# A change to a kernel

A Trainium2 kernel in raw Bass. Each change is traced through the code before it is run; then its result is given, and at the end why.

## The inputs

From the reference program:

~~~python
D_MODEL = 2048
BATCH = 1
SEQ = 256
DEPTH = 2
N_META = 16
HEAD_DIM = 64
SSM_WIDTH = D_MODEL // 2
SSM_GROUP = 16
SSM_GROUPS = SSM_WIDTH // SSM_GROUP
SSM_STATE = 64
FOX_WIDTH = D_MODEL // 4
FOX_HEADS = FOX_WIDTH // HEAD_DIM
DSA_WIDTH = D_MODEL - SSM_WIDTH - FOX_WIDTH
DSA_HEADS = DSA_WIDTH // HEAD_DIM
KV_RANK = D_MODEL // 16
IDX_HEADS = 16
IDX_DIM = 64
TOPK_MAX = 256
ROPE_THETA = 500000.0
ROT_DIM = HEAD_DIM // 4
D_FF = 11 * D_MODEL // 4
CONV_WIDTH = 3
Q_BLOCK = 128
LN_EPS = 1e-5
RMS_EPS = 1e-6
NEG_INF = -1e30
DT_MIN = 0.001
DT_MAX = 0.1
ALPHA = (2.0 * DEPTH) ** 0.25
BETA = (8.0 * DEPTH) ** -0.25
IN_SPLITS = (SSM_WIDTH, FOX_WIDTH, FOX_WIDTH, FOX_WIDTH, FOX_HEADS, DSA_WIDTH, KV_RANK,
             IDX_HEADS * IDX_DIM, IDX_DIM, IDX_HEADS)
IN_WIDTH = sum(IN_SPLITS)
SPLIT_POINTS = tuple(int(s) for s in np.cumsum(IN_SPLITS)[:-1])
GROUP_SPLIT_POINTS = (SSM_WIDTH, SSM_WIDTH + FOX_WIDTH)
kernel_name = 'hybrid_s5_fox_dsa_trunk'
~~~

The reference program's inputs, by name, type and shape:

~~~text
x: float32 [1, 256, 2048]
meta_tokens: float32 [16, 2048]
ln_in_g: float32 [2048]
ln_in_b: float32 [2048]
w_in: float32 [2, 2048, 4312]
ssm_lam_re: float32 [2, 64, 64]
ssm_lam_im: float32 [2, 64, 64]
ssm_log_dt: float32 [2, 64]
ssm_b_re: float32 [2, 64, 64, 16]
ssm_b_im: float32 [2, 64, 64, 16]
ssm_c_re: float32 [2, 64, 16, 64]
ssm_c_im: float32 [2, 64, 16, 64]
ssm_d: float32 [2, 1024]
ssm_glu_w: float32 [2, 1024, 1024]
ssm_glu_b: float32 [2, 1024]
fox_f_bias: float32 [2, 8]
kv_norm_g: float32 [2, 128]
w_kv_up: float32 [2, 128, 1024]
mix_norm_g: float32 [2, 2048]
w_out: float32 [2, 2048, 2048]
ln1_g: float32 [2, 2048]
ln1_b: float32 [2, 2048]
w_up: float32 [2, 2048, 11264]
conv_w: float32 [2, 3, 11264]
conv_b: float32 [2, 11264]
w_down: float32 [2, 5632, 2048]
ln2_g: float32 [2, 2048]
ln2_b: float32 [2, 2048]
~~~

## The kernel

This version passes the check below. Parts that the changes do not touch are left out, as marked.

~~~python
from contextlib import ExitStack
import concourse.bass as bass
import numpy as np
from concourse import mybir
F32 = mybir.dt.float32
F32R = mybir.dt.float32r
ALU = mybir.AluOpType
ACT = mybir.ActivationFunctionType
AX_X = mybir.AxisListType.X
P = 128
D_MODEL, SEQ, N_META, DEPTH = 2048, 256, 16, 2
NT = SEQ + N_META
# ... lines 13 to 16 left out
IDX_HEADS = 16
TOPK = min(256, SEQ // 4)
D_FF = 11 * D_MODEL // 4
ALPHA = (2.0 * DEPTH) ** 0.25
# ... lines 21 to 27 left out
DT = D_MODEL // P
FT = D_FF // P
UT = SSM_W // P
ST = SSM_W // GROUP * STATE // P
MASK_T = 96
QT = [(s, min(MASK_T, NT - s)) for s in range(0, NT, MASK_T)]
NQ = len(QT)
# ... lines 35 to 41 stand in the diff
SPLIT_PER_LAYER = sum(PHASES[p][0] * PHASES[p][1] for p in SPLIT)
def first_block(layer, phase):
    names = list(PHASES)
    return layer * BLOCKS_PER_LAYER + sum(PHASES[n][0] * PHASES[n][1] for n in names[:names.index(phase)])
def first_group(layer, phase):
    names = list(PHASES)[1:]
    return layer * GROUPS_PER_LAYER + sum(PHASES[n][0] for n in names[:names.index(phase)])
# ... lines 49 to 55 left out
CH = 4
NJ = NT // CH
PW = CH + 1
TILES_IN = 2 * PHASES["in"][0]
BLOCKS_IN = 2 * TILES_IN
WIDE = 4
# ... lines 62 to 68 left out
    return sum(b for _, b in IN_ORDER[0:max(n, 0)])
# ... lines 70 to 73 left out
KV_STEPS = {11: (0, 1), 12: (2, 3), 13: (4, 5), 14: (6, 7)}
GATE_STEP = 8
SIDE = [("rope", 0), ("ms", 0)] + [("rope", r) for r in range(1, 9)] + [("kv", t) for t in range(8)] + [("rope", r) for r in range(9, 13)]
# ... lines 77 to 83 stand in the diff
    kind, i = n // (HEADS * NQ), n % (HEADS * NQ)
    return kind, 2 * (i // (2 * NQ)) + i % 2, i % (2 * NQ) // 2
def index_unit(n):
# ... lines 87 to 89 left out
Y_BANKS = (2, 2, 2, 4, 5, 6)
# ... lines 91 to 109 left out
PARAM_COLS = _at
def hybrid_trunk(nc, x, stream, consts, params, ssm_b, ssm_c, w_kv, out):
    with ExitStack() as ctx:
        def sem(name):
            return ctx.enter_context(nc.semaphore(name))
        base = (nc.sbuf_base + 63) // 64 * 64
        cursor = {"at": base}
        def place(name, shape, dt=F32, at=None):
            size = 4 * int(np.prod(shape[1:]))
            where = cursor["at"] if at is None else at
            t = nc.alloc_sbuf_tensor_at(name, shape, dt, offset=where)
            if at is None:
                cursor["at"] += (size + 31) // 32 * 32
            return t, where + (size + 31) // 32 * 32
        h, _ = place("h", [P, DT, NT])
        x_lo, _ = place("x_lo", [P, DT, NT], F32R, at=base)
        raw, _ = place("raw", [P, SLOTS, KB, 2 * P])
        w_hi, _ = place("w_hi", [P, SLOTS, KB, 2 * P], F32R)
        par, _ = place("par", [P, PARAM_COLS])
        ones, _ = place("ones_p", [P, P])
        rstd, _ = place("rstd", [P, NT])
        low = cursor["at"]
        x_hi, e = place("x_hi", [P, DT, NT], F32R, at=low)
        high = e
        g_both, ffn_end = place("g_both", [P, 2, FT, NT], F32R, at=high)
        g_hi, g_lo = g_both[:, 0, :, :], g_both[:, 1, :, :]
        conv, e = place("conv", [P, 2, 2, NT], at=ffn_end)
        gate, e = place("gate", [P, 2, NT], at=e)
        prod, e = place("prod", [P, 2, NT], at=e)
# ... lines 139 to 145 stand in the diff
        sq_down, e = place("sq_down", [P, DT, NT], at=w_lo_end)
        assert e <= end, (e, end)
        proj, e = place("proj", [P, 36, NT], at=high)
        kv, e = place("kv", [P, 8, NT], at=e)
        y_lo = [place("gated_lo", [P, UT, NT], F32R, at=e)[0], place("attended_lo", [P, UT, NT], F32R, at=high)[0]]
        in_lo = [place("in_lo_a", [P, SLOTS // 2, KB, 2 * P], F32R, at=e)[0]]
# ... lines 152 to 161 left out
        sq_out, _ = place("sq_out", [P, DT, NT], at=mixer_end)
        v_tok, e = place("v_tok", [P, 2, NQ, 512], at=mixer_end)
        y_tok, e = place("y_tok", [P, 2, NQ, 512], at=e)
        gate_sq, _ = place("gate_sq", [P, UT, NT], at=e - UT * NT * 4)
        work, e2 = place("work", [P, 2, NQ, NT], at=e)
        probs, e2 = place("probs", [P, 3, NT], at=e2)
        pt, e2 = place("pt", [P, 2, NQ, MASK_T], at=e2)
        relu, e2 = place("relu", [P, 4, NT], at=e2)
# ... lines 170 to 199 left out
        ps = ctx.enter_context(nc.psum_tensor("ps", [P, 8, 512], F32))
# ... lines 201 to 203 left out
        def rope_tile(r):
            if r < 9:
                return proj[:, IQ0 + r - 1 if r else IK, :]
# ... lines 207 to 216 stand in the diff
            return gated_w[slot][:, :, :] if phase in ("late", "gated", "fox", "out") else w_lo[:, slot, :, :]
        def rope_bank(r):
            return side_bank("rope", r) if r < 13 else 2
        def param(name, at, n=1, rows=P):
            o = PARAM[name][0] + at
            return par[0:rows, o:o + n]
        w_loaded = [sem(f"w_loaded{s}") for s in range(SLOTS)]
        block_used = sem("block_used")
        hi_made, in_lo_made, lo_made = sem("hi_made"), sem("in_lo_made"), sem("lo_made")
        psum_free, in_read = sem("psum_free"), sem("in_read")
        x_loaded = [sem(f"x_loaded{c}") for c in range(4)]
# ... lines 228 to 234 stand in the diff
        turns_made, table_made, abs_made, zeroed = (sem(n) for n in ("turns_made", "table_made", "abs_made", "zeroed"))
        abp_made, abt_mm, abt_made, cap_made, k_mm, kexp_made, skip_made = (sem(n) for n in (
            "abp_made", "abt_mm", "abt_made", "cap_made", "k_mm", "kexp_made", "skip_made"))
        p_made, p_read, s_made, y_mm, y_read = (sem(n) for n in ("p_made", "p_read", "s_made", "y_mm", "y_read"))
        gelu_made, sig_made, glu_made, glu_sq, glu_ms, glu_sd, ymul = (sem(n) for n in (
            "gelu_made", "sig_made", "glu_made", "glu_sq", "glu_ms", "glu_sd", "ymul"))
        glu_summed = sem("glu_summed")
        rot_made, roped = sem("rot_made"), sem("roped")
        ckv_sq, ckv_ms, ckv_sd, ckv_normed, kv_mm, kv_made = (sem(n) for n in (
            "ckv_sq", "ckv_ms", "ckv_sd", "ckv_normed", "kv_mm", "kv_made"))
        f_neg, f_exp, f_ln, cum_made = sem("f_neg"), sem("f_exp"), sem("f_ln"), sem("cum_made")
        vt_made, v_made = sem("vt_made"), sem("v_made")
        iwt_made, iw_made = sem("iwt_made"), sem("iw_made")
        idx_mm, idx_relu, idx_used, bias_made = sem("idx_mm"), sem("idx_relu"), sem("idx_used"), sem("bias_made")
        score_made, max_made, prob_made, ptr_made, pt_made, o_made, den_made, o_read = (sem(n) for n in (
            "score_made", "max_made", "prob_made", "ptr_made", "pt_made", "o_made", "den_made", "o_read"))
        ysq, ysd, ynorm, yt_mm, yt_made = (sem(n) for n in ("ysq", "ysd", "ynorm", "yt_mm", "yt_made"))
        yhi_made, ylo_made = sem("yhi_made"), sem("ylo_made")
        cpar_made, conv_a, conv1_made, gate_made = sem("cpar_made"), sem("conv_a"), sem("conv1_made"), sem("gate_made")
        prod_made, ghi_made, g_made = sem("prod_made"), sem("ghi_made"), sem("g_made")
        dve_step = sem("dve_step")
        stored = sem("stored")
        block = ctx.enter_context(nc.Block())
        @block.sync
        def _(sp):
# ... lines 260 to 262 left out
            for b in range(SLOTS):
                sp.dma_start(raw[:, b, :, :], stream[b].rearrange("p (k m) -> p k m", k=KB)).then_inc(w_loaded[b], 16)
            for l in range(DEPTH):
                mixer, gates, ffn = (first_block(l, p) + SLOTS for p in ("in", "glu", "late"))
                end_at = min(first_block(l + 1, "in") + SLOTS, DEPTH * BLOCKS_PER_LAYER)
                for first, last, free, count in ((mixer, gates, in_lo_made, first_low(l, "in")),
                                                 (gates, ffn, block_used, gates - SLOTS),
                                                 (ffn, end_at, lo_made, first_low(l, "late"))):
                    with sp.Fori(0, (last - first) // SLOTS) as it:
                        for b in range(SLOTS):
                            src = stream[bass.ds(it * SLOTS + (first + b), 1), :, :].rearrange("a p (k m) -> p (a k) m", k=KB)
                            sp.wait_ge(free, it * SLOTS + (count + b + 1))
                            sp.dma_start(raw[:, b, :, :], src).then_inc(w_loaded[b], 16)
            for c in range(4):
                sp.wait_ge(h_made, CHUNKS * 2 * DEPTH + 2 * (c + 1))
# ... lines 278 to 280 left out
        def _(pool):
            nc.gpsimd.memset(ones[:, :], 1.0).then_inc(ones_made, 1)
            for l in range(DEPTH):
# ... lines 284 to 292 left out
                if l == DEPTH - 1:
                    nc.gpsimd.memset(proj[:, IQ0:IQ0 + 8, 0:LAST_T0[0]], 0.0).then_inc(zeroed, 1)
                    nc.gpsimd.memset(proj[:, FQ0:FQ0 + 8, 0:LAST_T0[0]], 0.0).then_inc(zeroed, 1)
        @block.tensor
        def _(pe):
            def query_t0(l):
                return LAST_T0[0] if l == DEPTH - 1 else 0
            def products(l, phase, rhs, ready, t0=0, wide=None):
# ... lines 301 to 307 stand in the diff
                            n = g * blocks + b
                            slot = (b0 + n) % SLOTS
                            pe.wait_ge(lo_made, it * (body * blocks) + (s0 + n + 1))
                            if wide:
                                wide_block(phase, slot, b, 2 * (g % 2), blocks * KB, wide, ready if g == 0 else None, t0)
# ... lines 313 to 319 stand in the diff
            def split_block(phase, slot, b, bank, tiles, rhs, ready=None, t0=0, part=range(KB)):
                lo_w = w_low(phase, slot)
                for kk in part:
                    k = b * KB + kk
                    if ready and k % 2 == 0:
                        pe.wait_ge(*ready(k))
                    hi, lo = (x[:, t0:NT] for x in rhs(k))
# ... lines 327 to 332 left out
                if KB - 1 in part:
                    mm.then_inc(block_used, 1)
            def wide_block(phase, slot, b, bank, tiles, both, ready, t0):
# ... lines 336 to 346 left out
                mm.then_inc(block_used, 1)
            def x_parts(k):
                return x_hi[:, k, :], x_lo[:, k, :]
            def first_norm_sums():
                for k in range(DT):
                    if k % 4 == 0:
                        pe.wait_ge(x_loaded[k // 4], 16)
                    mm = pe.matmul(ps[:, 4, 0:NT], ones[:, :], h[:, k, :], start=k == 0, stop=k == DT - 1)
                mm.then_inc(mean_made, 1)
                pe.wait_ge(sq_summed, 1)
                for k in range(2):
# ... lines 358 to 374 stand in the diff
                if l * UT + m:
                    pe.wait_ge(p_read, l * UT + m)
# ... lines 377 to 411 left out
            def in_blocks(l, blocks):
                for n in blocks:
                    t, b = IN_ORDER[n]
                    slot = (first_block(l, "in") + n) % SLOTS
                    if b == 0 and t < WIDE:
                        pe.wait_ge(psum_free, first_group(l, "glu") + 2)
# ... lines 418 to 421 left out
                    t0 = query_t0(l) if IQ0 <= t < IQ0 + 8 or FQ0 <= t < FQ0 + 4 else 0
# ... lines 423 to 430 left out
                    mm.then_inc(block_used, 1)
            def side_free(l, kind, n):
# ... lines 433 to 435 left out
                before, i = SIDE[at]
# ... lines 437 to 550 left out
            def gate_half(l, i):
                g, n, part = i // 4, i // 2, i % 2
# ... lines 553 to 575 left out
            for l in range(DEPTH):
                ln = 2 * l + 1
# ... lines 578 to 642 left out
                    fox_block(l, n)
                for q in range(NQ):
                    output_transposes(l, 1, q)
# ... lines 646 to 657 stand in the diff
            def cast(l, phase, n, loop=0):
                b = first_block(l, phase) + n
                slot = b % SLOTS
                act.wait_ge(w_loaded[slot], loop * (16 // SLOTS) + (b // SLOTS + 1) * 16)
                if b >= SLOTS:
                    act.wait_ge(block_used, loop + (b - SLOTS + 1))
                act.activation(w_hi[:, slot, :, :], raw[:, slot, :, :], ACT.Copy).then_inc(hi_made, 1)
            def layer_norm(n, gain, shift):
                if n == 0:
                    for c in range(4):
                        act.wait_ge(centered, c + 1)
                        act.activation(sq_first[:, 4 * c:4 * c + 4, :], h[:, 4 * c:4 * c + 4, :], ACT.Square).then_inc(squared, 1)
# ... lines 670 to 676 stand in the diff
                    act.wait_ge(scaled, CHUNKS * n + c + 1)
                    for k in range(2 * c, 2 * c + 2):
                        last = act.activation(h[:, k, :], h[:, k, :], ACT.Identity, bias=param(shift[0], shift[1] + k),
                                              scale=param(gain[0], gain[1] + k))
                    last.then_inc(h_made, 1)
# ... lines 682 to 691 stand in the diff
            layer_norm(0, ("ln_in_g", 0), ("ln_in_b", 0))
            for l in range(DEPTH):
                ln = 2 * l + 1
# ... lines 695 to 702 left out
                def read_tile(n):
                    t = IN_ORDER[n][0]
                    bank = t if t < WIDE else t % 2
                    act.wait_ge(block_used, first_block(l, "in") + n + 1)
# ... lines 707 to 732 left out
                def read_kernel(m):
                    act.wait_ge(k_mm, l * UT + m + 1)
                    for e in range(4):
                        rows = slice(32 * e, 32 * e + 32)
                        last = act.activation(kexp[rows, :, e, :], ps[rows, 6, 0:P].rearrange("p (k q) -> p k q", k=CH), ACT.Copy)
                    last.then_inc(kexp_made, 1)
# ... lines 739 to 835 left out
                for n in range(UNITS + 3):
# ... lines 837 to 844 left out
                    if n in (7, 15):
                        g = n // 8
                        act.wait_ge(block_used, first_block(l, "late") + 4 * (g + 1))
                        t = slice(LAST_T0[0] if l == DEPTH - 1 else 0, NT)
                        act.activation(proj[:, DQ0 + 2 * g:DQ0 + 2 * g + 2, t], ps[:, 0:2, t], ACT.Copy, scale=SCALE).then_inc(psum_free, 1)
# ... lines 850 to 883 left out
                for n in range(4, 8):
                    cast(l, "fox", n)
# ... lines 886 to 895 stand in the diff
                    conv_at = PARAM["conv"][0] + n * 8
                    if isinstance(i, int):
# ... lines 898 to 902 left out
                    act.wait_ge(block_used, i * 4 + (first_block(l, "up") + 4 * (g + 1)))
# ... lines 904 to 906 left out
                    act.wait_ge(psum_free, i + (first_group(l, "up") + g + 3))
# ... lines 908 to 915 left out
                for n in range(4):
                    cast(l, "up", 4 * (FT - 1) + n)
                convolve(FT - 2, 0)
                for n in range(4):
                    cast(l, "down", n)
                convolve(FT - 1, 1)
# ... lines 922 to 929 stand in the diff
                layer_norm(ln + 1, ("ln2_g", l * DT), ("ln2_b", l * DT))
# ... lines 931 to 936 stand in the diff
                return steps["n"]
            def after(n=None):
                dve.wait_ge(dve_step, steps["n"] if n is None else n)
            def spread(ap, n):
                return ap.unsqueeze(1).to_broadcast([ap.shape[0], n, ap.shape[1]])
            def low_part(l, phase, n, loop=0):
                b = first_block(l, phase) + n
                slot = b % SLOTS
                dve.wait_ge(hi_made, loop + (first_split(l, phase) + n + 1))
                dve.tensor_tensor(w_low(phase, slot), raw[:, slot, :, :], w_hi[:, slot, :, :].bitcast(F32),
                                  ALU.subtract).then_inc(in_lo_made if phase == "in" else lo_made, 1)
            def first_norm_stats():
                dve.wait_ge(mean_made, 1)
                for c in range(4):
                    h4 = h[:, 4 * c:4 * c + 4, :]
                    dve.scalar_tensor_tensor(out=h4, in0=spread(ps[:, 4, 0:NT], 4), scalar=-1.0 / D_MODEL, in1=h4,
                                             op0=ALU.mult, op1=ALU.add).then_inc(centered, 1)
                for c in range(1, 4):
                    dve.wait_ge(squared, c + 1)
                    if c > 1:
                        after()
# ... lines 958 to 984 stand in the diff
                    dve.wait_ge(mean_made, n + 1)
                    mark(dve.tensor_scalar(shift, ps[:, 5, 0:NT], -1.0 / D_MODEL, None, ALU.mult))
                    after()
                    mark(dve.tensor_tensor(shift_sq, shift, shift, ALU.mult))
# ... lines 989 to 1007 stand in the diff
                            after(unshifted[c // 2])
                        h2 = h[:, 2 * c:2 * c + 2, :]
                        dve.tensor_tensor(h2, h2, spread(rstd[:, :], 2), ALU.mult).then_inc(scaled, 1)
                    if n and c in (0, 2, 4):
                        unshifted.append(unshift(c // 2 + 1))
                    if low_parts and c in late_lows:
                        low_part(*low_parts, 4 - len(late_lows) + late_lows.index(c))
# ... lines 1015 to 1019 left out
            def residual(l, phase, g):
                blocks = PHASES[phase][1]
                bank = 0 if phase == "gated" else 2 * (g % 2)
                dve.wait_ge(block_used, first_block(l, phase) + blocks * (g + 1))
                t0 = LAST_T0[phase == "down"] if l == DEPTH - 1 else 0
                h2, t = h[:, 2 * g:2 * g + 2, :], slice(t0, NT)
                acc = ps[:, bank:bank + 2, t]
                if t0 and phase in ("gated", "down"):
                    mark(dve.tensor_scalar(h2[:, :, 0:t0], x_lo[:, 2 * g:2 * g + 2, 0:t0].bitcast(F32), ALPHA, None, ALU.mult))
# ... lines 1029 to 1060 stand in the diff
                    dve.wait_ge(table_made, n)
                mark(dve.tensor_tensor(turns[:, 0, :, :], angle[:, 4 * m:4 * m + 4, CH:PW].to_broadcast([P, 4, NJ]),
                                       spread(const("time")[:, NT // 2 - NJ // 2:NT // 2 + NJ // 2], 4), ALU.mult))
                dve.tensor_tensor(decay[:, :, :], mag[:, 4 * m:4 * m + 4, CH:PW].to_broadcast([P, 4, 2 * NJ]),
                                  spread(const("later"), 4), ALU.mult)
                after()
                mark(dve.tensor_scalar(turns[:, 1, :, :], turns[:, 0, :, :], ROUND, ROUND, ALU.add, ALU.subtract))
# ... lines 1068 to 1073 left out
            def input_terms(m):
# ... lines 1075 to 1078 left out
                for c in range(2):
                    last = dve.tensor_tensor(two[:, 4 * c:4 * c + 4, :, :], tripled(b_st[:, m, 1 - c, :, :], CH, 2),
                                             tripled(im[:, c, :, :], GROUP, 3), ALU.mult)
                mark(last)
            def input_powers(l, m):
# ... lines 1084 to 1088 left out
                for half in range(2):
                    rows = slice(64 * half, 64 * half + 64)
                    last = dve.tensor_tensor(
                        abp[rows, :, :, :, GROUP * half:GROUP * half + GROUP].rearrange("p s c e q -> p (c e) s q"),
                        terms[rows, 0, :, 0:CH, :], terms[rows, 1, :, 0:CH, :], ALU.subtract)
                last.then_inc(abp_made, 1)
            def output_terms(l, m):
# ... lines 1096 to 1098 left out
                for c in range(2):
                    last = dve.tensor_tensor(terms[:, 1, 4 * c:4 * c + 4, :, :], tripled(c_st[:, m, 1 - c, :, :], PW, 2),
                                             tripled(a_im[:, m, c, :, :], GROUP, 3), ALU.mult)
                mark(last)
            def output_powers(l, m):
# ... lines 1104 to 1107 left out
                for half in range(2):
                    rows = slice(64 * half, 64 * half + 64)
                    last = dve.tensor_tensor(
                        cap[rows, m % 2, :, :, :, GROUP * half:GROUP * half + GROUP].rearrange("p c e k q -> p (c e) k q"),
                        terms[rows, 0, :, :, :], terms[rows, 1, :, :, :], ALU.add)
                last.then_inc(cap_made, 1)
            def kernel_skip(l, m):
                n = l * UT + m
                dve.wait_ge(kexp_made, n + 1)
                dve.scalar_tensor_tensor(out=kexp[:, 0, :, :], in0=const("ident").rearrange("p (e q) -> p e q", e=4),
                                         scalar=param("d_skip", n), in1=kexp[:, 0, :, :], op0=ALU.mult, op1=ALU.add).then_inc(skip_made, 1)
            t1, t2, z = (rot[:, c, :, :, :] for c in range(3))
            spare = [t1, t2, z, states[:, :, :, :]]
            def turn_sums(l, m):
                n = l * UT + m
                sums = ps[:, 4:8, 0:2 * NJ].rearrange("p e (c j) -> p e c j", c=2)
# ... lines 1124 to 1146 left out
            for l in range(DEPTH):
                ln = 2 * l + 1
# ... lines 1149 to 1293 left out
                for q, (qs, qn) in enumerate(QT):
                    last = dve.tensor_scalar(iw_tok[0:qn, q, 0:24], ps[0:qn, 6, 32 * q:32 * q + 24], IDX_HEADS ** -0.5, None,
# ... lines 1296 to 1339 left out
                def sparse_bias():
# ... lines 1341 to 1344 left out
                    for q, (qs, qn) in enumerate(QT):
# ... lines 1346 to 1348 left out
                        last = dve.scalar_tensor_tensor(out=dsa_bias[0:qn, q, qs:qs + qn], in0=work[0:qn, 1, q, qs:qs + qn],
# ... lines 1350 to 1359 left out
                def output_read(kind, q):
# ... lines 1361 to 1363 left out
                    for t in range(4):
                        last = dve.tensor_scalar(proj[:, 4 * kind + t, qs:qs + qn], ps[:, Y_BANKS[n], t * MASK_T:t * MASK_T + qn],
# ... lines 1366 to 1373 left out
                for n in range(UNITS + 2):
# ... lines 1375 to 1392 left out
                    if n == 1:
# ... lines 1394 to 1396 left out
                        dve.tensor_tensor(gate_sq[:, 6:8, :], gate_sq[:, 6:8, :], gate_sq[:, 4:6, :], ALU.add).then_inc(glu_summed, 1)
# ... lines 1398 to 1405 left out
                    if GATE_NORM + 4 <= n < GATE_NORM + 8:
                        for k in range(2 * (n - GATE_NORM - 4), 2 * (n - GATE_NORM - 4) + 2):
                            last = dve.scalar_tensor_tensor(out=yssm[:, k, :], in0=yssm[:, k, :], scalar=param("mix_g", l * DT + k),
                                                            in1=rstd[:, :], op0=ALU.mult, op1=ALU.mult)
                        if k % 4 == 3:
                            last.then_inc(ymul, 1)
# ... lines 1412 to 1434 left out
                for n in range(4, 8):
                    low_part(l, "fox", n)
                    residual(l, "fox", n - 2)
                    if n == 5:
                        low_y(3)
                for n in range(6, 8):
# ... lines 1441 to 1455 stand in the diff
                    cv = conv[:, odd, :, :]
                    dve.wait_ge(conv_a, i * 2 + 2 * n + 2)
                    for tap in (1, 2):
                        if tap == 2:
                            dve.wait_ge(conv1_made, i * 2 + 2 * n + 2)
                        for j in range(2):
                            last = dve.scalar_tensor_tensor(
# ... lines 1463 to 1465 left out
                            if tap == 1:
                                last.then_inc(conv1_made, 1)
                    last.then_inc(psum_free, 1)
                    dve.wait_ge(gate_made, i + n + 1)
                    hi = g_hi[:, g:g + 1, :] if isinstance(i, int) else g_hi[:, bass.ds(i + g, 1), :]
                    lo = g_lo[:, g:g + 1, :] if isinstance(i, int) else g_lo[:, bass.ds(i + g, 1), :]
                    pr_ = prod[:, odd:odd + 1, :]
                    dve.tensor_tensor(pr_, gate[:, odd:odd + 1, :], cv[:, 0:1, :], ALU.mult).then_inc(prod_made, 1)
                    dve.tensor_tensor(hi, gate[:, odd:odd + 1, :], cv[:, 0:1, :], ALU.mult).then_inc(ghi_made, 1)
                    dve.wait_ge(prod_made, i + n + 1)
                    dve.wait_ge(ghi_made, i + n + 1)
                    dve.tensor_tensor(lo, pr_, hi.bitcast(F32), ALU.subtract).then_inc(g_made, 1)
# ... lines 1478 to 1484 left out
                convolve(FT - 2, 0)
                for n in range(4):
                    low_part(l, "down", n)
                convolve(FT - 1, 1)
                blocks = PHASES["down"][1]
                for g in range(8):
# ... lines 1491 to 1501 stand in the diff
    return a.T.reshape(f // P, P, t).transpose(1, 0, 2)
def blocks_of(w):
    k, m = w.shape
    return w.reshape(k // (KB * P), KB, P, m // (2 * P), 2 * P).transpose(3, 0, 2, 1, 4).reshape(-1, P, KB * 2 * P)
# ... lines 1506 to 1512 left out
        at, n = CONST[name]
# ... lines 1514 to 1534 left out
    for part in (slice(r, r + HEADS) for r in (0, 32, 64, 96)):
# ... lines 1536 to 1544 left out
        at = np.cumsum([0, 1024, 512, 512, 512, 8, 512, 128, 1024, 64, 16])
# ... lines 1546 to 1589 left out
~~~

## The check

Each version is built for the chip and then run in the instruction-level simulator with its race detector on. The run must end, and the outputs must be finite and agree with the reference within bounds. A version can fail by a data race, a semaphore race, a deadlock, NaN or inf, wrong values, a read of memory that it has not written, or a refusal by the build. The simulator fills memory that was never written with NaN and refuses most reads of bytes that still belong to an earlier tile.

## Change 1, to the kernel above

~~~diff
--- before.py
+++ after.py
@@ -35,7 +35,7 @@
 KB = 4
 SLOTS = 4
 PHASES = {"in": (15, DT // KB, 1), "glu": (4, UT // KB, 4), "late": (2, DT // KB, 2), "gated": (8, UT // KB, 4),
-          "fox": (8, 1, 1), "out": (8, 1, 4), "up": (FT, DT // KB, 2), "down": (8, FT // KB, 4)}
+          "fox": (8, 1, 1), "out": (8, 1, 8), "up": (FT, DT // KB, 2), "down": (8, FT // KB, 8)}
 SPLIT = ("in", "late", "gated", "fox", "out", "up", "down")
 BLOCKS_PER_LAYER = sum(g * b for g, b, _ in PHASES.values())
 GROUPS_PER_LAYER = sum(g for p, (g, _, _) in PHASES.items() if p != "in")
@@ -77,7 +77,9 @@
 def side_bank(kind, n):
     return 2 + SIDE.index((kind, n)) % 2
 CHUNKS = DT // 2
-PIVOT = 3 * DT // 4
+PIVOT = 4
+EARLY = 6
+NORM_PARTS = 1 + (DT - EARLY) // 2
 LAST_T0 = (N_META - 2, N_META)
 UNITS = 2 * HEADS * NQ
 def unit(n):
@@ -139,7 +141,8 @@
         cpar, e = place("cpar", [P, 2, 8], at=e)
         w_lo, e = place("w_lo", [P, SLOTS, KB, 2 * P], F32R, at=e)
         w_lo_end = e
-        hsum, _ = place("hsum", [P, 2, NT], at=ffn_end)
+        hsum, e2 = place("hsum", [P, 2, NT], at=ffn_end)
+        pivot, _ = place("pivot", [P, NT], at=e2)
         assert e <= nc.sbuf_usable_end, (e, nc.sbuf_usable_end)
         end = nc.sbuf_usable_end
         sq_first, _ = place("sq_first", [P, DT, NT], at=high)
@@ -207,10 +210,10 @@
             return kv[:, r - 9, :] if r < 13 else proj[:, DQ0 + r - 13, :]
         def squares_of(n):
             return (sq_down if n % 2 == 0 else sq_out) if n else sq_first
-        def chunk(c):
-            return slice(4 * c, 4 * c + 4) if c < PIVOT // 4 else slice(PIVOT + 2 * c - 6, PIVOT + 2 * c - 4)
-        def norm_base(n):
-            return 5 * n - 1 if n else 0
+        def squared_by(n, part):
+            return 4 + NORM_PARTS * (n - 1) + part + 1
+        def group_done(n, g):
+            return first_group((n - 1) // 2, "out" if n % 2 else "down") + g + 3
         def w_low(phase, slot):
             if phase == "in":
                 return in_lo[slot // 2][:, slot % 2, :, :]
@@ -228,7 +231,7 @@
         par_loaded, mix_loaded, ones_made = sem("par_loaded"), sem("mix_loaded"), sem("ones_made")
         mean_made, centered, squared, var_made, dev_made = (sem(n) for n in (
             "mean_made", "centered", "squared", "var_made", "dev_made"))
-        pivot_made, spread_made = sem("pivot_made"), sem("spread_made")
+        pivot_made, spread_made, mean_summed = sem("pivot_made"), sem("spread_made"), sem("mean_summed")
         h_summed, sq_summed, scaled = sem("h_summed"), sem("sq_summed"), sem("scaled")
         h_made, xhi_made, xlo_made = sem("h_made"), sem("xhi_made"), sem("xlo_made")
         dt_made, freq_made, trig_made, c_made = (sem(n) for n in ("dt_made", "freq_made", "trig_made", "c_made"))
@@ -301,7 +304,8 @@
                 groups, blocks, body = PHASES[phase]
                 b0, g0 = first_block(l, phase), first_group(l, phase)
                 s0 = first_low(l, phase)
-                with pe.Fori(0, groups // body) as it:
+                with ExitStack() as loop:
+                    it = loop.enter_context(pe.Fori(0, groups // body)) if groups > body else 0
                     for g in range(body):
                         pe.wait_ge(psum_free, it * body + g0 + g + 1)
                         for b in range(blocks):
@@ -313,7 +317,7 @@
                             else:
                                 split_block(phase, slot, b, 2 * (g % 2), blocks * KB, rhs, ready if g == 0 else None, t0)
                         if phase != "up" and g == 2:
-                            pe.wait_ge(h_summed, it * body + (PIVOT // 2 * (2 * l + (phase == "down")) + 2))
+                            pe.wait_ge(h_summed, 2 * (2 * l + (phase == "down")) + 2)
                             for k in range(2):
                                 mm = pe.matmul(ps[:, 4, 0:NT], ones[:, :], hsum[:, k, :], start=k == 0, stop=k == 1)
                             mm.then_inc(pivot_made, 1)
@@ -358,17 +362,21 @@
                     mm = pe.matmul(ps[:, 6, 0:NT], ones[:, :], sq_first[:, k, :], start=k == 0, stop=k == 1)
                 mm.then_inc(var_made, 1)
             def layer_norm_sums(n):
-                for g in range(PIVOT // 2, 8):
-                    pe.wait_ge(centered, norm_base(n) + 4 + g - PIVOT // 2)
-                    for k in range(2 * g, 2 * g + 2):
-                        mm = pe.matmul(ps[:, 5, 0:NT], ones[:, :], h[:, k, :], start=k == PIVOT, stop=k == DT - 1)
+                last = [(h, DT - 2), (h, DT - 1)]
+                folded = [(hsum, 0), (hsum, 1)]
+                for i, (part, k) in enumerate(last + folded if n % 2 else folded + last):
+                    if k == DT - 2:
+                        pe.wait_ge(psum_free, group_done(n, 7))
+                    elif k == 0:
+                        pe.wait_ge(mean_summed, n)
+                    mm = pe.matmul(ps[:, 5, 0:NT], ones[:, :], part[:, k, :], start=i == 0, stop=i == 3)
                 mm.then_inc(mean_made, 1)
-                pe.wait_ge(sq_summed, n + 1)
-                for k in range(4):
-                    if k == 2:
-                        pe.wait_ge(squared, norm_base(n) + 5)
-                    tile = squares_of(n)[:, k if k < 2 else DT - 4 + k, :]
-                    mm = pe.matmul(ps[:, 6, 0:NT], ones[:, :], tile, start=k == 0, stop=k == 3)
+                for i, k in enumerate((DT - 2, DT - 1, 0, 1)):
+                    if k == DT - 2:
+                        pe.wait_ge(squared, squared_by(n, NORM_PARTS - 1))
+                    elif k == 0:
+                        pe.wait_ge(sq_summed, n + 1)
+                    mm = pe.matmul(ps[:, 6, 0:NT], ones[:, :], squares_of(n)[:, k, :], start=i == 0, stop=i == 3)
                 mm.then_inc(var_made, 1)
             def decay_transposes(l, m):
                 pe.wait_ge(abp_made, l * UT + m + 1)
@@ -646,12 +654,10 @@
                 for n in range(4, 8):
                     fox_block(l, n)
                 products(l, "out", lambda k: (y_hi[:, UT + KB + k, :], y_lo[1][:, KB + k, :]), lambda k: (ylo_made, 4 * l + 4), query_t0(l))
-                pe.wait_ge(psum_free, first_group(l, "out") + 8 + 2)
                 layer_norm_sums(ln)
                 products(l, "up", x_parts, lambda k: (xlo_made, CHUNKS * ln + k // 2 + 1), LAST_T0[0] if l == DEPTH - 1 else 0)
                 products(l, "down", lambda k: (g_hi[:, k, :], g_lo[:, k, :]), lambda k: (g_made, FT * l + k + 2),
                          LAST_T0[1] if l == DEPTH - 1 else 0, (lambda k: g_both[:, :, k, :]) if l == DEPTH - 1 else None)
-                pe.wait_ge(psum_free, first_group(l, "down") + 8 + 2)
                 layer_norm_sums(ln + 1)
         @block.scalar
         def _(act):
@@ -670,7 +676,7 @@
                     act.wait_ge(var_made, 1)
                     act.activation(rstd[:, :], ps[:, 6, 0:NT], ACT.Sqrt, bias=LN_EPS, scale=1.0 / D_MODEL).then_inc(dev_made, 1)
                 else:
-                    pivot_square(n, 4)
+                    group_square(n, 7)
                     act.wait_ge(spread_made, n)
                     act.activation(rstd[:, :], rstd[:, :], ACT.Sqrt, bias=LN_EPS).then_inc(dev_made, 1)
                 for c in range(CHUNKS):
@@ -682,10 +688,12 @@
                     if n < 2 * DEPTH:
                         act.wait_ge(h_made, CHUNKS * n + c + 1)
                         act.activation(x_hi[:, 2 * c:2 * c + 2, :], h[:, 2 * c:2 * c + 2, :], ACT.Copy).then_inc(xhi_made, 1)
-            def pivot_square(n, c):
-                t = chunk(c)
-                act.wait_ge(centered, norm_base(n) + c + 1)
-                act.activation(squares_of(n)[:, t, :], h[:, t, :], ACT.Square).then_inc(squared, 1)
+            def early_square(n):
+                act.wait_ge(centered, 4 + n)
+                act.activation(squares_of(n)[:, 0:EARLY, :], h[:, 0:EARLY, :], ACT.Square).then_inc(squared, 1)
+            def group_square(n, g):
+                act.wait_ge(psum_free, group_done(n, g))
+                act.activation(squares_of(n)[:, 2 * g:2 * g + 2, :], h[:, 2 * g:2 * g + 2, :], ACT.Square).then_inc(squared, 1)
             for n in range(SLOTS):
                 cast(0, "in", n)
             act.wait_ge(par_loaded, 16)
@@ -886,10 +894,12 @@
                 high_part(3)
                 for n in range(8):
                     cast(l, "out", n)
-                for c in range(4):
-                    pivot_square(ln, c)
+                early_square(ln)
+                group_square(ln, 3)
                 for n in range(4):
                     cast(l, "up", n)
+                    if n < 3:
+                        group_square(ln, 4 + n)
                 layer_norm(ln, ("ln1_g", l * DT), ("ln1_b", l * DT))
                 def convolve(g, odd, i=0):
                     n = FT * l + g
@@ -922,8 +932,10 @@
                 blocks = PHASES["down"][1]
                 for n in range(4, 8 * blocks):
                     cast(l, "down", n)
-                    if 7 * blocks + 4 <= n < 7 * blocks + 8:
-                        pivot_square(ln + 1, n - 7 * blocks - 4)
+                    if n == 3 * blocks + 10:
+                        early_square(ln + 1)
+                    if n >= 4 * blocks and n % blocks == 6:
+                        group_square(ln + 1, n // blocks - 1)
                 if l + 1 < DEPTH:
                     for n in range(SLOTS):
                         cast(l + 1, "in", n)
@@ -931,6 +943,7 @@
         @block.vector
         def _(dve):
             steps = {"n": 0}
+            sums = {}
             def mark(ins):
                 steps["n"] += 1
                 ins.then_inc(dve_step, 1)
@@ -958,27 +971,44 @@
                     mark(dve.tensor_tensor(sq_first[:, 0:4, :], sq_first[:, 0:4, :], sq_first[:, 4 * c:4 * c + 4, :], ALU.add))
                 after()
                 dve.tensor_tensor(sq_first[:, 0:2, :], sq_first[:, 0:2, :], sq_first[:, 2:4, :], ALU.add).then_inc(sq_summed, 1)
-            def take_pivot(n, c):
-                t = chunk(c)
-                dve.wait_ge(pivot_made, 2 * n)
-                after()
-                dve.scalar_tensor_tensor(out=h[:, t, :], in0=spread(ps[:, 4, 0:NT], t.stop - t.start), scalar=-1.0 / (P * PIVOT),
-                                         in1=h[:, t, :], op0=ALU.mult, op1=ALU.add).then_inc(centered, 1)
-            def fold_squares(n, c):
+            def take_pivot(n):
+                dve.wait_ge(pivot_made, n)
+                mark(dve.tensor_scalar(pivot[:, :], ps[:, 4, 0:NT], -1.0 / (P * PIVOT), None, ALU.mult))
+            def center_early(n):
+                after()
+                dve.tensor_tensor(h[:, 0:EARLY, :], h[:, 0:EARLY, :], spread(pivot[:, :], EARLY), ALU.add).then_inc(centered, 1)
+            def sum_means(n, g):
+                h2 = h[:, 2 * g:2 * g + 2, :]
+                if g == 3:
+                    dve.wait_ge(centered, 4 + n)
+                    dve.wait_ge(psum_free, group_done(n, 3))
+                    made = dve.tensor_tensor(hsum[:, :, :], h[:, 4:6, :], h2, ALU.add)
+                else:
+                    dve.wait_ge(psum_free, group_done(n, g))
+                    after(sums["mean"])
+                    made = dve.tensor_tensor(hsum[:, :, :], hsum[:, :, :], h2, ALU.add)
+                if g == 6:
+                    made.then_inc(mean_summed, 1)
+                else:
+                    sums["mean"] = mark(made)
+            def fold_squares(n, part):
                 sq = squares_of(n)
-                dve.wait_ge(squared, norm_base(n) + c + 1)
-                if c > 1:
-                    after()
-                if c < 3:
-                    mark(dve.tensor_tensor(sq[:, 0:4, :], sq[:, 0:4, :], sq[:, 4 * c:4 * c + 4, :], ALU.add))
-                else:
+                dve.wait_ge(squared, squared_by(n, part))
+                if part == 0:
                     mark(dve.tensor_tensor(sq[:, 0:2, :], sq[:, 0:2, :], sq[:, 2:4, :], ALU.add))
                     after()
-                    dve.tensor_tensor(sq[:, 0:2, :], sq[:, 0:2, :], sq[:, PIVOT:PIVOT + 2, :], ALU.add).then_inc(sq_summed, 1)
+                    sums["square"] = mark(dve.tensor_tensor(sq[:, 0:2, :], sq[:, 0:2, :], sq[:, 4:6, :], ALU.add))
+                else:
+                    g = part + 2
+                    after(sums["square"])
+                    made = dve.tensor_tensor(sq[:, 0:2, :], sq[:, 0:2, :], sq[:, 2 * g:2 * g + 2, :], ALU.add)
+                    if g == 6:
+                        made.then_inc(sq_summed, 1)
+                    else:
+                        sums["square"] = mark(made)
             def layer_norm(n, low_parts=None):
                 if n:
-                    take_pivot(n, 4)
-                    if low_parts:
+                    if low_parts and n % 2 == 0:
                         low_part(*low_parts, 0)
                     shift, shift_sq = squares_of(n)[:, 4, :], squares_of(n)[:, 5, :]
                     dve.wait_ge(sq_summed, n + 1)
@@ -989,19 +1019,17 @@
                     def unshift(c):
                         h4 = h[:, 4 * c:4 * c + 4, :]
                         return mark(dve.tensor_tensor(h4, h4, spread(shift, 4), ALU.add))
-                    unshifted = [unshift(0)]
                     dve.wait_ge(var_made, n + 1)
                     after()
                     dve.scalar_tensor_tensor(out=rstd[:, :], in0=ps[:, 6, 0:NT], scalar=1.0 / D_MODEL, in1=shift_sq,
                                              op0=ALU.mult, op1=ALU.subtract).then_inc(spread_made, 1)
-                    if low_parts:
-                        low_part(*low_parts, 1)
+                    unshifted = [unshift(0)]
                 else:
                     first_norm_stats()
                 dve.wait_ge(dev_made, n + 1)
                 mark(dve.reciprocal(rstd[:, :], rstd[:, :]))
                 after()
-                late_lows = (1, 4, 5, 6) if n == 0 else (3, 5) if low_parts and low_parts[1] == "up" else (4, 6)
+                late_lows = (1, 4, 5, 6) if n == 0 else (1, 3, 5) if n % 2 else (1, 4, 6)
                 for c in range(CHUNKS + 2):
                     if c < CHUNKS:
                         if n and c % 2 == 0:
@@ -1029,32 +1057,46 @@
                     after()
                 if phase in ("fox", "out"):
                     dve.tensor_tensor(h2[:, :, t], h2[:, :, t], acc, ALU.add).then_inc(psum_free, 1)
-                    dve.wait_ge(psum_free, first_group(l, phase) + g + 3)
-                elif phase == "down" and l == DEPTH - 1:
-                    n = NT - LAST_T0[1]
-                    mark(dve.scalar_tensor_tensor(out=h2[:, :, t], in0=x_lo[:, 2 * g:2 * g + 2, t].bitcast(F32), scalar=ALPHA,
-                                                  in1=ps[:, bank:bank + 2, 0:n], op0=ALU.mult, op1=ALU.add))
-                    after()
-                    dve.tensor_tensor(h2[:, :, t], h2[:, :, t], ps[:, bank:bank + 2, n:2 * n], ALU.add).then_inc(psum_free, 1)
-                    dve.wait_ge(psum_free, first_group(l, phase) + g + 3)
-                    mark(dve.scalar_tensor_tensor(out=h2, in0=x_hi[:, 2 * g:2 * g + 2, :].bitcast(F32), scalar=ALPHA, in1=h2,
-                                                  op0=ALU.mult, op1=ALU.add))
                 else:
                     dve.scalar_tensor_tensor(out=h2[:, :, t], in0=x_lo[:, 2 * g:2 * g + 2, t].bitcast(F32), scalar=ALPHA,
                                              in1=acc, op0=ALU.mult, op1=ALU.add).then_inc(psum_free, 1)
                     dve.wait_ge(psum_free, first_group(l, phase) + g + 3)
                     mark(dve.scalar_tensor_tensor(out=h2, in0=x_hi[:, 2 * g:2 * g + 2, :].bitcast(F32), scalar=ALPHA, in1=h2,
                                                   op0=ALU.mult, op1=ALU.add))
-                if g < PIVOT // 2 and phase not in ("gated", "fox"):
+            def before_out(l, g):
+                h2 = h[:, 2 * g:2 * g + 2, :]
+                dve.wait_ge(psum_free, first_group(l, "fox") + g + 3)
+                after()
+                mark(dve.tensor_tensor(h2, h2, spread(pivot[:, :], 2), ALU.add))
+            def before_down(l, g):
+                h2, hi, lo = (x[:, 2 * g:2 * g + 2, :] for x in (h, x_hi, x_lo))
+                dve.wait_ge(block_used, first_block(l, "down") + 1)
+                mark(dve.scalar_tensor_tensor(out=h2, in0=hi.bitcast(F32), scalar=1.0, in1=lo.bitcast(F32), op0=ALU.mult, op1=ALU.add))
+                after()
+                if g < 3:
+                    mark(dve.tensor_scalar(h2, h2, ALPHA, None, ALU.mult))
+                else:
+                    mark(dve.scalar_tensor_tensor(out=h2, in0=h2, scalar=ALPHA, in1=spread(pivot[:, :], 2), op0=ALU.mult, op1=ALU.add))
+            def after_down(l, g):
+                bank = 2 * (g % 2)
+                dve.wait_ge(block_used, first_block(l, "down") + PHASES["down"][1] * (g + 1))
+                h2, t0 = h[:, 2 * g:2 * g + 2, :], LAST_T0[1] if l == DEPTH - 1 else 0
+                n = NT - t0
+                after()
+                if t0:
+                    mark(dve.tensor_tensor(h2[:, :, t0:NT], h2[:, :, t0:NT], ps[:, bank:bank + 2, 0:n], ALU.add))
                     after()
-                    n = PIVOT // 2 * (2 * l + (phase == "down")) + g
-                    if g == 2:
-                        dve.wait_ge(pivot_made, 2 * (2 * l + (phase == "down")) + 1)
-                    if g == 0:
-                        dve.tensor_copy(hsum[:, :, :], h2).then_inc(h_summed, 1)
-                    else:
-                        dve.wait_ge(h_summed, n)
-                        dve.tensor_tensor(hsum[:, :, :], hsum[:, :, :], h2, ALU.add).then_inc(h_summed, 1)
+                    dve.tensor_tensor(h2[:, :, t0:NT], h2[:, :, t0:NT], ps[:, bank:bank + 2, n:2 * n], ALU.add).then_inc(psum_free, 1)
+                else:
+                    dve.tensor_tensor(h2, h2, ps[:, bank:bank + 2, 0:NT], ALU.add).then_inc(psum_free, 1)
+            def sum_pivot(n, g):
+                h2 = h[:, 2 * g:2 * g + 2, :]
+                dve.wait_ge(psum_free, group_done(n, g))
+                if g == 0:
+                    dve.tensor_copy(hsum[:, :, :], h2).then_inc(h_summed, 1)
+                else:
+                    dve.wait_ge(h_summed, 2 * n - 1)
+                    dve.tensor_tensor(hsum[:, :, :], hsum[:, :, :], h2, ALU.add).then_inc(h_summed, 1)
             def turns_of(l, m):
                 n = l * UT + m
                 if n:
@@ -1441,15 +1483,28 @@
                     low_part(l, "out", n - 6)
                     residual(l, "fox", n)
                 low_part(l, "out", 2)
-                for g in range(7):
+                for g in range(8):
                     if g < 5:
                         low_part(l, "out", g + 3)
+                    if g == 7:
+                        low_part(l, "up", 0)
                     residual(l, "out", g)
-                for c in range(4):
-                    take_pivot(ln, c)
-                for c in range(1, 4):
-                    fold_squares(ln, c)
-                residual(l, "out", 7)
+                    if g < 2:
+                        sum_pivot(ln, g)
+                    if g == 2:
+                        take_pivot(ln)
+                    if g == 3:
+                        center_early(ln)
+                    if g >= 4:
+                        sum_means(ln, g - 1)
+                    if g == 5:
+                        fold_squares(ln, 0)
+                    if 2 <= g < 7:
+                        before_out(l, g + 1)
+                    if g == 6:
+                        fold_squares(ln, 1)
+                for part in range(2, 5):
+                    fold_squares(ln, part)
                 layer_norm(ln, (l, "up"))
                 def convolve(g, odd, i=0):
                     n = FT * l + g
@@ -1491,11 +1546,22 @@
                     for n in range(4, blocks + 4):
                         if g * blocks + n < 8 * blocks:
                             low_part(l, "down", g * blocks + n)
-                        if g == 7 and n < 8:
-                            take_pivot(ln + 1, n - 4)
-                        if g == 7 and 8 <= n < 11:
-                            fold_squares(ln + 1, n - 7)
-                    residual(l, "down", g)
+                        if n == 5 and g >= 4:
+                            sum_means(ln + 1, g - 1)
+                        if n == 6:
+                            if g == 3:
+                                take_pivot(ln + 1)
+                                after()
+                            before_down(l, g)
+                        if n == 8 and g == 3:
+                            center_early(ln + 1)
+                        if n == 8 and g == 4:
+                            fold_squares(ln + 1, 0)
+                        if n == 10 and g >= 4:
+                            fold_squares(ln + 1, g - 3)
+                    after_down(l, g)
+                    if g < 2:
+                        sum_pivot(ln + 1, g)
                 layer_norm(ln + 1, (l + 1, "in") if l + 1 < DEPTH else None)
 def feature_major(a):
     t, f = a.shape
~~~

### Trace

1. The hunks in order.
- `PHASES` sets body 8 for "out" and "down".
- `PIVOT` becomes 4; `EARLY` = 6 and `NORM_PARTS` = 1 + 10 // 2 = 6 are new.
- `pivot` [P, NT] is placed after `hsum`.
- `squared_by` and `group_done` replace `chunk` and `norm_base`; `mean_summed` is a new semaphore.
- `products` drops the Fori when groups equals body.
- The `h_summed` target of the pivot matmul into bank 4 becomes 2 per norm.
- `layer_norm_sums` reads `h` tiles 14 and 15 plus `hsum` into bank 5, and four square tiles into bank 6. Two PE waits on `psum_free` move inside it.
- ACT gets `early_square` and `group_square`, with new call sites.
- DVE gets `take_pivot`, `center_early`, `sum_means`, `fold_squares`, `before_out`, `before_down`, `after_down` and `sum_pivot`. `residual` loses a wait in its fox/out arm, and the out and down loops are rewritten.

2. Space. `hsum` is 2·272·4 = 2176 bytes and `pivot` 1088, so together they take 3264 bytes from `ffn_end`. `conv` starts there and takes 4·272·4 = 4352, so in the FFN both lie inside `conv`. `sum_pivot(ln + 1, 0)` follows the final `convolve`, whose products were waited for by `dve.wait_ge(prod_made, ...)`. In the mixer, what lies at `ffn_end` + 2176 depends on left-out placements; no claim is made there.

3. Is the pivot chain able to start? For n = 1, `sum_pivot(1, 0)` brings `h_summed` to 1. `sum_pivot(1, 1)` waits for 1 and brings it to 2. PE at g = 2 waits for `2 * 0 + 2` = 2, then increments `pivot_made` to 1, and `take_pivot(1)` waits for 1. For n = 2 the targets are 3, 4 and 2. The divisor P·4 matches groups 0 and 1, four tiles. The chain closes.

4. Square counts. Norm 0 gives `squared` = 4. Each later norm adds one early square and groups 3 to 7, six in all. `squared_by(1, 0)` = 5, `squared_by(1, 5)` = 10 and `squared_by(2, 0)` = 11 agree. `centered` is 4 after norm 0 and rises by one per norm, which meets `4 + n`.

5. Could the out loop lock up? ACT issues all eight out casts, then waits for `center_early` from DVE g = 3. Casts 4 to 7 need out blocks 0 to 3 used, which need low parts 0 to 3, issued by g = 0. DVE at g = 5 waits for the early square, and at g = 6 for `group_square(ln, 3)`, which needs only residual 3. `low_part(l, "up", 0)` at g = 7 needs `cast(l, "up", 0)`, which waits for out block 4. No cycle appears.

6. The down loop, 11 blocks per group. `early_square` follows cast 43; `center_early` follows low part 33 + 8 = 41. `group_square(3)` follows cast 50, and `fold_squares(·, 1)` follows low part 44 + 10 = 54. In the last group, `fold_squares(·, 4)` follows low part 87 and needs the group 6 square issued after cast 83. These waits advance.

7. The removed wait. The fox/out arm formerly ended in `dve.wait_ge(psum_free, first_group(l, phase) + g + 3)`. Is the fox write of `h` group 0 still ordered before the out read? With F = `first_group(l, "fox")`, PE starts out group 0 after `psum_free` ≥ F + 9. That is fox residual 6 done. DVE then waits for that block's `block_used`, which orders groups 0 to 6. Groups 3 to 7 also get the direct wait in `before_out`.

8. The new write in `before_out`: `mark(dve.tensor_tensor(h2, h2, spread(pivot[:, :], 2), ALU.add))`. Its own input is guarded: `after()` follows `take_pivot`'s mark. Who orders its output before `residual(l, "out", g)` reads the same `h2`? In `residual` the only `after()` ahead of the add is indented under `if t0 and phase in ("gated", "down")`, so "out" skips it. What remains is `block_used` ≥ first_block + g + 1.

9. Trip g = 5. The end of trip 4 issues `sum_means(ln, 3)` and then `before_out(l, 5)`. Trip 5 issues no low part and goes straight to `residual(l, "out", 5)`: a `block_used` wait, then `dve.tensor_tensor(h2[:, :, t], h2[:, :, t], acc, ALU.add)`. PE block 5 waited for `psum_free` = G + 6 with G = `first_group(l, "out")`, which is residual 3, and for `low_part(l, "out", 5)`, issued in trip 2. Both precede `before_out(l, 5)` on DVE. So that block can be counted before the pivot add completes.

10. Trip g = 3 is the first case. `before_out(l, 3)` ends trip 2. Between it and residual 3 stands only `low_part(l, "out", 6)`, which waits for `hi_made` from a cast gated by out block 2. PE block 3 needs residual 1 and `low_part` 3, both earlier. Nothing waits for the mark here either. One intervening DVE op was seen to remove the staleness on chip, but that is no semaphore order; trip 5 lacks even that op.

11. Does queue order on DVE close it? The Trainium skill's VectorE page says the per-op DRAIN does not make a same-engine read-after-write safe, and lists stale tails read without a semaphore. Queue order is therefore issue order only. The kernel itself waits between dependent DVE ops, as in `dve.wait_ge(prod_made, i + n + 1)` before `lo`. The suspicion stands.

12. The twin path on down: `after_down` has `after()` before its add, so `before_down`'s mark is waited for. `before_down` overwrites `h`, and its second op follows `after()`. `center_early` starts with `after()`; on out, the adds of groups 0 and 1 were waited for through `sum_pivot`. For group 2, whose add is unmarked, nothing printed after `residual(l, "out", 2)` waits for `psum_free` G + 5 before `center_early`, other than residual 3's `block_used`. PE block 3 needs only G + 4. That is a second unordered read-after-write of `h` tiles 4 and 5.

13. Operands are legal: the new DVE ops read at most one PSUM tensor, and `pivot` is a plain SBUF broadcast. Counts and loops close, so neither a hang nor a wrong formula comes first. The forecast is a data race on `h` in the out phase of layer 0: first `before_out(l, 3)` against `residual(l, "out", 3)`, then `center_early` against residual 2, then trips 4 to 7. The missing order holds on every schedule.

Verdict before the run: it fails with a data race (chance of passing: 10 in 100).

### Result

The version failed with a data race.

~~~text
RaceCondition: Single-core race (core 0)
READ(h_49) without proper synchronization with prior op WRITE(h_49) which is DVE instruction #715, but this READ is only synchronized with DVE instructions through #714.
Prior Instruction I-17782 : DVE TensorTensor wait:S[dve_step]>=207 out=[dt.float32@h_49_set+1632:[[4352, 128], [1, 544]]] in=[dt.float32@h_49_set+1632:[[4352, 128], [1, 544]], dt.float32@pivot_64_set:[[272, 128], [0, 2], [1, 272]]] op=AluOpType.add  update:S[dve_step]++1
Current Instruction I-17786 : DVE TensorTensor wait:S[block_used]>=104 out=[dt.float32@h_49_set+1632:[[4352, 128], [1, 544]]] in=[dt.float32@h_49_set+1632:[[4352, 128], [1, 544]], dt.float32@ps_set+1024:[[4096, 128], [512, 2], [1, 272]]] op=AluOpType.add  update:S[psum_free]++1
~~~

## Trying a fix

Steps 8 to 10 found this. Offset 1632 = 6·272 names group 3: prior #715 is `before_out(l, 3)`, the current read is residual 3, covered only through #714. A wait for the latest mark before the fox/out add supplies the order and serves trips 3 to 7 alike.

~~~diff
--- before.py
+++ after.py
@@ -1057,4 +1057,5 @@
                     after()
                 if phase in ("fox", "out"):
+                    after()
                     dve.tensor_tensor(h2[:, :, t], h2[:, :, t], acc, ALU.add).then_inc(psum_free, 1)
                 else:
~~~

Each out add now waits for the `before_out` mark on its tiles. That mark belongs to an earlier DVE instruction, so the wait cannot block a cycle, and no count or placement changes. The `after()` in `center_early` waits for the mark of `before_out(l, 3)`, issued after residual 2, which should cover tiles 4 and 5. The remaining risk is a hidden overlap in the mixer, such as the early `low_part(l, "up", 0)` into `w_lo`, whose neighbours are left out. Chance of passing: 82 in 100.

The patched version passed the check.

The run confirms that the added `after()` orders the pivot adds before the out adds and that the mixer placement, open in the forecast, passes; the patched version was not run on a chip. "Each out add now waits for the `before_out` mark on its tiles" holds only for groups 3 to 7: groups 0 to 2 have no such write. There, and in all fox adds, the wait looks redundant. Trip 7 also waits for the later `fold_squares(ln, 1)` mark, which its add does not need. No part of the change is lost.

## Why change 1 failed

Rule: on DVE a same-engine read-after-write needs a semaphore wait that covers the writer, or an explicit drain. The check enforces it, and the Trainium skill's VectorE page says the per-op DRAIN does not replace the semaphore. The original kernel had no pivot add between the fox and out adds; its post-add `psum_free` wait ordered each add before later readers.

Chip (not run): for the reported pair `low_part(l, "out", 6)` stands between, and one intervening DVE op removed the measured staleness. Trips 5 and 6 have none, but the page measured a tail read and a scalar operand, not this full-tile read. Harm is unclear; the order is truly absent.

The trace in hindsight. The forecast of the failure and of its first pair was right. Steps 8 and 10 decided it: the unwaited mark, then trip 3 as first case. Recounted: `squared_by` values, casts 43, 50 and 83, low parts 41, 54 and 87, and the F and G targets all hold. Step 12's last claim, repeated in step 13's list, is false.

Step 12's second fault, residual 2 against `center_early`, is not one by the detector's count. The message counts DVE instructions "through #714", so a wait on a mark covers all DVE ops issued before the marked one. `center_early` starts with `after()`, which on "out" waits for the mark of `before_out(l, 3)`, issued after residual 2. On "down" it waits for the mark of `before_down(l, 3)`, issued after `after_down` for group 2. The step looked only for a wait on `psum_free`. The patched version leaves `center_early` as it was and passed. Step 7's finding that fox writes of groups 0 to 2 were already ordered through PE stands.

To carry over. When a change inserts a marked in-place DVE update ahead of an existing accumulate on the same tile, or removes a post-add wait, check that each later DVE reader is ordered after the semaphore increment of the last writer, or of a DVE op issued after it, by its own wait, by an earlier wait on DVE or through another engine, or that an explicit DVE drain stands between writer and reader. A wait on `block_used` supplies that order only if PE itself waited, directly or through another engine, for such an increment before it raised the count.
